# A change to a kernel

A Trainium2 kernel in raw Bass. Each change is traced through the code before it is run; then its result is given, and at the end why.

## The inputs

From the reference program:

~~~python
D_MODEL = 1024
BATCH = 1
SEQ = 256
DEPTH = 2
N_EVEN = (DEPTH + 1) // 2
N_ODD = DEPTH // 2
D_PLE = 256
D_FF = 2816
EPS = 1e-6
N_NORMS = 5
NEG_BIG = -1e30
F_MIN = 1e-6
LB_MAX = 0.999
A_HEADS = 8
A_HEAD_DIM = 64
A_WIDTH = A_HEADS * A_HEAD_DIM
A_CHUNK = 128
B_HEADS = 4
B_KEY_DIM = 128
B_VAL_DIM = 128
B_KW = B_HEADS * B_KEY_DIM
B_VW = B_HEADS * B_VAL_DIM
B_CHUNK = 64
EVEN_IN = 2 * A_WIDTH + 2 * B_KW + 2 * B_VW
EVEN_OUT = A_WIDTH + B_VW
C_HEADS = 8
C_NOPE = 128
C_ROPE = 64
C_V = 128
C_QK = C_NOPE + C_ROPE
Q_LORA = 384
KV_LORA = 256
ODD_IN = Q_LORA + KV_LORA + C_ROPE
ATTN_BLOCK = 128
ROPE_THETA = 10000.0
ATTN_SCALE = C_QK ** -0.5
DEPTH_2 = 1
ATTN_HEADS = 6
ATTN_HEAD_DIM = 64
ATTN_WIDTH = ATTN_HEADS * ATTN_HEAD_DIM
MOBA_BLOCK = 256
MOBA_TOPK = 3
MOBA_QUERY_CHUNK = 64
SSD_HEADS = 6
SSD_HEAD_DIM = 64
SSD_WIDTH = SSD_HEADS * SSD_HEAD_DIM
SSD_GROUPS = 2
SSD_STATE = 128
SSD_CONV = 4
SSD_CHUNK = 128
XBC_WIDTH = SSD_WIDTH + 2 * SSD_GROUPS * SSD_STATE
def setup_inputs(seed=0):
    out = dict(first_inputs(seed))
    for name, value in second_inputs(seed + 1).items():
        if name != "x":
            out[name + "_2"] = value
    return out
def setup_inputs(seed=0):
    import zlib
    import numpy as np
    out = dict(_drawn_inputs(seed))
    spreads = {}
    factors = {'gmlp_v_norm': 8.0,
     'gmlp_b_s': 8.0,
     'hgrn_out_norm': 8.0,
     'mla_q_a_norm': 8.0,
     'mla_kv_a_norm': 8.0,
     'mla_q_norm': 8.0,
     'mla_k_norm': 8.0,
     'conv_b_2': 7.12,
     'd_skip_2': 23.657,
     'ssd_norm_2': 15.111,
     'norm_ffn_2': 2.918,
     'norm_mix_2': 3.086,
     'dt_bias_2': 2.812,
     'a_log_2': 3.428,
     'pool_scale_2': 8.0}
    for name, (base, spread) in spreads.items():
        noise = np.random.default_rng([zlib.crc32(name.encode()), seed]).standard_normal(out[name].shape)
        drawn = base * np.exp(spread * noise) if base else spread * noise
        out[name] = __import__('jax').numpy.asarray(drawn.astype(out[name].dtype))
    for name, factor in factors.items():
        out[name] = (out[name] * factor).astype(out[name].dtype)
    return out
~~~

## The kernel

This version passes the check below. Parts that the changes do not touch are left out, as marked.

~~~python
import math
from contextlib import ExitStack
import concourse.bass as bass
from concourse import mybir
class Steps:
    def __init__(self, sem, names, calls=1):
        self.sem, self.names, self.calls, self.said = sem, names, calls, 0
    def after(self, name, call=0):
        return call * len(self.names) + self.names.index(name) + 1
    def done(self, instruction, name, call=0):
        self.said += 1
        assert self.said == self.after(name, call), (name, self.names[(self.said - 1) % len(self.names)])
        instruction.then_inc(self.sem, 1)
def build_block(nc, io, out):
    f32, f32r, i32 = mybir.dt.float32, mybir.dt.float32r, mybir.dt.int32
    ALU, ACT, AX = mybir.AluOpType, mybir.ActivationFunctionType, mybir.AxisListType
    P = 128
    T, D = io["x"].shape[1:]
    TT = T // P
    KT = D // P
# ... lines 21 to 28 left out
    PLAN = ["ffn", "even", "ffn", "ple", "ffn", "mla", "ffn", "ple", "hybrid", "ffn"]
# ... lines 30 to 48 left out
    with ExitStack() as stack:
# ... lines 50 to 59 left out
        hth = sb("hth", [P, KT, T], f32r)
        htl = sb("htl", [P, KT, T], f32r)
# ... lines 62 to 99 left out
        def bank(b, w=512):
            return ps[:, b, 0:w]
# ... lines 102 to 107 left out
        weights_used = sem("weights_used")
# ... lines 109 to 115 left out
        x_ready = sem("x_ready")
        half_ready = sem("half_ready")
# ... lines 118 to 171 left out
        def split_high(act, n):
            if n < 2:
                act.wait_ge(first_loaded[n], 32)
                nc.scalar.activation(first_part(wh, n, 0), first_part(raw, n, 0), ACT.Copy).then_inc(first_high, 1)
                act.wait_ge(raw_loaded[n], 32)
                nc.scalar.activation(first_part(wh, n, 1), first_part(raw, n, 1), ACT.Copy).then_inc(high_ready, 1)
# ... lines 178 to 206 left out
        def product(o, xh, xl, a, b, first, last):
            nc.tensor.matmul(o, xh, b, start=first, stop=False)
            nc.tensor.matmul(o, xh, a, start=False, stop=False)
            return nc.tensor.matmul(o, xl, a, start=False, stop=last)
        def by_rows(outs, k, n, kk, w, first, last, off=0, cols_n=None):
            c = cols_n or w
            a, b = wh[:, n % RING, kk * w + off:kk * w + off + c], wl[:, n % RING, kk * w + off:kk * w + off + c]
            for tt in range(TT):
                m = product(outs[tt], hth[:, k, tt * P:(tt + 1) * P], htl[:, k, tt * P:(tt + 1) * P], a, b, first, last)
            return m
        def by_columns(o, k, n, kk, w, off, first, last):
            c = kk * w + off
            a, b = high_of(n)[:, c:c + P], low_of(n)[:, c:c + P]
            nc.tensor.matmul(o, b, hth[:, k, :], start=first, stop=False)
            nc.tensor.matmul(o, a, hth[:, k, :], start=False, stop=False)
            return nc.tensor.matmul(o, a, htl[:, k, :], start=False, stop=last)
        def project_out(pe, s, c, n, by_halves=True, rest=None, order=(0, 1, 2, 3)):
            for j in range(4):
# ... lines 225 to 229 left out
                for i, (kk, half, tt) in enumerate(pieces):
                    k, at = 2 * order[j] + kk, kk * D + half * 512
                    m = product(bank(4 + 2 * tt + half), hth[:, k, tt * P:(tt + 1) * P], htl[:, k, tt * P:(tt + 1) * P],
                                wh[:, (n + j) % RING, at:at + 512], wl[:, (n + j) % RING, at:at + 512], j + kk == 0, j + kk == 4)
                    if j == 3 and i == 3:
                        m.then_inc(half_ready if by_halves else tile_ready, 1)
# ... lines 236 to 276 left out
        def turn_x(pe, s, b, to):
            if s == 0:
                pe.wait_ge(x_loaded, 16 * TT)
            else:
                pe.wait_ge(x_ready, 4 * (s - 1) + (3 + b // 2 if PLAN[s - 1] == "ple" else 2 * (b // 2 + 1)))
            turn_bank(b, KT, x, to)
        def turn_act(act, s, c, n_k, gain=None, banks=(0, 1, 2, 3), dst=None, part=None, order=(0, 1, 2, 3)):
            dst = hth if dst is None else dst
            for i in range(*(part or (0, (n_k + 1) // 2))):
                b = order[i]
                act.wait_ge(turned, bank_base[s][c] + i + 1)
                for k in range(2 * b, min(2 * b + 2, n_k)):
                    o = (k % 2) * T
                    g = 1.0 if gain is None else cols[:, gain + k:gain + k + 1]
                    m = nc.scalar.activation(dst[:, k, :], ps[:, banks[b], o:o + T], ACT.Copy, scale=g)
                m.then_inc(cols_high, 1)
        def turn_dve(dve, s, c, n_k, gain=None, banks=(0, 1, 2, 3), dst=None, dst_h=None, part=None, order=(0, 1, 2, 3)):
            dst = htl if dst is None else dst
            dst_h = hth if dst_h is None else dst_h
            for i in range(*(part or (0, (n_k + 1) // 2))):
                b = order[i]
                dve.wait_ge(cols_high, bank_base[s][c] + i + 1)
                for k in range(2 * b, min(2 * b + 2, n_k)):
                    o = (k % 2) * T
                    g = 1.0 if gain is None else cols[:, gain + k:gain + k + 1]
                    m = nc.vector.scalar_tensor_tensor(out=dst[:, k, :], in0=ps[:, banks[b], o:o + T], scalar=g,
                                                       in1=dst_h[:, k, :].bitcast(f32), op0=ALU.mult, op1=ALU.subtract)
                m.then_inc(cols_low, 1)
# ... lines 305 to 310 left out
        def turn_tile(pe, s, tt, u):
            pe.wait_ge(x_ready, 4 * (s - 1) + 2 * tt + u + 1)
# ... lines 313 to 315 left out
        def tile_act(act, s, tt, u, gain):
            act.wait_ge(turned, bank_base[s][0] + 2 * tt + u + 1)
            for k in range(4 * u, 4 * u + 4):
                m = nc.scalar.activation(hth[:, k, tt * P:(tt + 1) * P], tile_turned(tt, u, k), ACT.Copy,
                                         scale=cols[:, gain + k:gain + k + 1])
# ... lines 321 to 323 left out
        def tile_dve(dve, s, tt, u, gain):
            for k in range(4 * u, 4 * u + 4):
# ... lines 326 to 329 left out
                m = nc.vector.scalar_tensor_tensor(out=htl[:, k, tt * P:(tt + 1) * P], in0=tile_turned(tt, u, k),
                                                   scalar=cols[:, gain + k:gain + k + 1], in1=hth[:, k, tt * P:(tt + 1) * P].bitcast(f32),
# ... lines 332 to 342 left out
        def norm_act(act, s, gain, banks=(0, 1, 2, 3)):
            if s == 0:
                turn_act(act, s, 0, KT, gain, banks, part=(0, 1))
                act_ahead.through(act, 0)
                turn_act(act, s, 0, KT, gain, banks, part=(1, 3))
                act_ahead.through(act, 1)
                turn_act(act, s, 0, KT, gain, banks, part=(3, 4))
            elif gain is not None:
                turn_act(act, s, 0, KT, gain, banks, part=(0, 2))
                act_ahead.through(act, base[s] + 1)
                turn_act(act, s, 0, KT, gain, banks, part=(2, 4))
            if s == 0:
                act.wait_ge(x_loaded, 16 * TT)
            else:
                act.wait_ge(x_ready, 4 * s)
# ... lines 358 to 360 left out
        def norm_tiles_act(act, s, gain):
            for u in range(2):
                tile_act(act, s, 1, u, gain)
            nc.scalar.activation(xn[:, 1, :], x[:, 1, :], ACT.Square, scale=1 / math.sqrt(D),
                                 accum_out=mean_sq[:, 1:2]).then_inc(sq_ready, 1)
        def norm_pool(pool, s):
            for tt in range(TT):
                pool.wait_ge(sq_ready, TT * s + tt + 1)
# ... lines 369 to 374 stand in the diff
                dve_ahead.through(dve, 0)
                turn_dve(dve, s, 0, KT, gain, banks, part=(1, 3))
# ... lines 377 to 383 stand in the diff
            eng.wait_ge(rstd_ready, TT * (s + 1))
        def rms_diagonals(dve, s, r):
            rms(dve, s)
# ... lines 387 to 398 left out
        def add_result(dve, s, scale):
            following = base[s] + SLOTS_OF[PLAN[s]]
            dve_ahead.through(dve, following)
            for half in range(2):
                if half == 0:
                    dve.wait_ge(half_ready, len([p for p in PLAN[:s] if p != "ple"]) + 1)
                else:
                    dve.wait_ge(weights_used, base[s] + SLOTS_OF[PLAN[s]])
                for tt in range(TT):
# ... lines 408 to 413 stand in the diff
            d = w_down.rearrange("(k p) n -> p k n", p=P)
            def gate_up(slot, half, c0):
                v = raw_view(slot, 4, 2 * HC)
# ... lines 417 to 421 left out
            for j in range(2):
                if n == 0:
                    for i, (part, loaded) in enumerate(((slice(0, 2), first_loaded[j]), (slice(2, 4), raw_loaded[j]))):
                        for dst, src in gate_up(j, j, 0):
                            sp.dma_start(dst[:, part, :], src[:, part, :]).then_inc(loaded, 16)
# ... lines 427 to 439 left out
        def ffn_pe(pe, n, s, f):
            def gate_up(place, k, b=0):
                m = by_rows([bank(b), bank(b + 1)], k, place, k % 4, 2 * HC, k == 0, k == KT - 1)
                if k % 4 == 3:
                    m.then_inc(weights_used, 1)
            def down(place, first, last, halfway=None):
# ... lines 446 to 449 left out
                for i, (kk, tt, half) in enumerate(pieces):
                    at = kk * D + half * 512
                    m = product(bank(4 + 2 * tt + half), h[:, tt, kk * P:(kk + 1) * P], l[:, tt, kk * P:(kk + 1) * P],
# ... lines 453 to 456 left out
                    elif last and i == 3:
                        m.then_inc(half_ready, 1)
# ... lines 459 to 461 left out
            def turn_product(b=2):
                for tt in range(TT):
                    for kk in range(2):
                        at = tt * HC + kk * P
# ... lines 466 to 473 stand in the diff
                for b in range(4):
                    if s == 0 and b % 2 == 0:
                        for _ in range(8 if b == 0 else 0):
# ... lines 477 to 483 left out
                    if b == 0 and s > 0:
                        turn_x(pe, s, 2, FFN_BANKS[2])
                        turn_x(pe, s, 3, FFN_BANKS[3])
            def first_by_tiles(pe):
                for tt in range(TT):
                    for u in range(2):
                        take_slot(pe, n + u)
                        for kk in range(4):
                            k, at = 4 * u + kk, kk * 2 * HC
                            tile_by(pe, s, tt, k)
                            m = product(bank(tt), hth[:, k, tt * P:(tt + 1) * P], htl[:, k, tt * P:(tt + 1) * P],
                                        high_of(n + u)[:, at:at + 2 * HC], low_of(n + u)[:, at:at + 2 * HC], k == 0, k == KT - 1)
# ... lines 496 to 543 left out
        def ffn_act(act, n, s, f):
# ... lines 545 to 555 left out
            def high(c):
                act.wait_ge(blocks_moved, c * 16 + f * (NCH - 2) * 16)
                nc.scalar.activation(prod_tiles(prod_h), moved_tiles, ACT.Copy).then_inc(prod_high, 1)
            def high_turned(i, b, to):
                act.wait_ge(prod_turned, 2 * f + i)
                nc.scalar.activation(to[:, :, :], bank(b).rearrange("p (t k) -> p t k", t=TT), ACT.Copy)\
                  .then_inc(prod_high, 1)
            def split(c, j):
# ... lines 564 to 566 left out
                nc.scalar.activation(wh[:, r, :], raw[:, r, :], ACT.Copy).then_inc(high_ready, 1)
            if after_ple(s):
                norm_tiles_act(act, s, FFN_GAIN[f])
            else:
                norm_act(act, s, FFN_GAIN[f], FFN_BANKS)
# ... lines 572 to 598 left out
            if s + 1 in ple_of:
                turn_act(act, s + 1, 0, 2, dst=p_high, banks=(3,))
            act_ahead.before(act, n + FFN_SLOTS - 1)
        def ffn_dve(dve, n, s, f):
# ... lines 603 to 612 left out
            def low(c):
                dve.wait_ge(prod_high, c + (f * NCH + 1))
                nc.vector.tensor_tensor(prod_tiles(prod_l), moved_tiles, prod_tiles(prod_h).bitcast(f32),
                                        ALU.subtract).then_inc(prod_low, 1)
# ... lines 617 to 625 left out
            if after_ple(s):
                for u in range(2):
                    tile_dve(dve, s, 1, u, FFN_GAIN[f])
            else:
                norm_dve(dve, s, FFN_GAIN[f], FFN_BANKS)
# ... lines 631 to 656 left out
        FFN_BANKS = (2, 3, 4, 6)
# ... lines 658 to 660 left out
        FFN_GAIN = [GAINS, GAINS + 2 * KT, GAINS + 5 * KT, GAINS + 7 * KT, FFN2]
        fs = {s: PLAN[:s].count("ffn") for s in range(len(PLAN))}
# ... lines 663 to 742 left out
        def ple_act(act, s, l):
# ... lines 744 to 751 left out
            def part(tt, half):
# ... lines 753 to 760 left out
            def squares(tt, half):
                act.wait_ge(ple_vector.sem, ple_vector.after(f"product{tt}{half}", l))
# ... lines 763 to 791 left out
        def ple_dve(dve, s, l):
# ... lines 793 to 801 left out
            def gain(tt):
                for half in range(2):
                    o = slice(half * 512, (half + 1) * 512)
                    dve.wait_ge(ple_vector.sem, ple_vector.after(f"product{tt}{half}", l))
                    ple_vector.done(nc.vector.tensor_tensor(gained[:, tt, o], xn[:, tt, o], gain_row[:, o], ALU.mult), f"gained{tt}{half}", l)
            def add(tt):
                dve.wait_ge(ple_rstd.sem, ple_rstd.after(f"rstd{tt}", l))
                dve.wait_ge(ple_vector.sem, ple_vector.after(f"gained{tt}1", l))
                for half in range(2):
                    o = slice(half * 512, (half + 1) * 512)
                    nc.vector.scalar_tensor_tensor(out=x[:, tt, o], in0=gained[:, tt, o], scalar=ple_rs[:, tt:tt + 1],
                                                   in1=x[:, tt, o], op0=ALU.mult, op1=ALU.add).then_inc(x_ready, 1)
# ... lines 814 to 896 left out
        def even_pe(pe, s):
# ... lines 898 to 909 left out
            for b in range(4):
                turn_x(pe, s, b, b)
# ... lines 912 to 957 left out
            def under_g(k):
# ... lines 959 to 967 left out
                if k == 5:
# ... lines 969 to 971 left out
                    turn_bank(0, KT, xn, TURN_BANKS[0])
                    turn_bank(1, KT, xn, TURN_BANKS[1])
# ... lines 974 to 992 left out
            def out_piece(k, tt, half):
                r, at = (n + 12 + k // 2) % RING, (k % 2) * D + half * 512
                return product(bank(4 + 2 * tt + half), hth[:, k, tt * P:(tt + 1) * P], htl[:, k, tt * P:(tt + 1) * P],
                               wh[:, r, at:at + 512], wl[:, r, at:at + 512], k == 0, k == KT - 1)
# ... lines 997 to 1000 left out
            out_piece(0, 0, 0)
            turned_by(pe, s, 1, 2)
            out_piece(0, 0, 1)
            output(1)
            pe.wait_ge(EV_ACT.sem, EV_ACT.after("g"))
            for tt, k in ((1, 0), (0, 1), (1, 1)):
                for half in range(2):
                    m = out_piece(k, tt, half)
            m.then_inc(weights_used, 1)
            for j in range(1, 4):
                take_slot(pe, n + 12 + j)
                turned_by(pe, s, 1, j + 1)
                pieces = [(kk, half, tt) for kk in range(2) for half in range(2) for tt in range(TT)]
# ... lines 1014 to 1019 stand in the diff
                        turn_bank(2, KT, xn, TURN_BANKS[2])
                        turn_bank(3, KT, xn, TURN_BANKS[3])
                    if j == 3 and i == 3:
                        m.then_inc(half_ready, 1)
                m.then_inc(weights_used, 1)
        def even_act(act, s):
            n = base[s]
            act.wait_ge(x_ready, 4 * (s - 1))
            act.dma_start(e_w, io["gmlp_w_s"][0].rearrange("h t s -> t h s")).then_inc(w_loaded, 16)
            norm_act(act, s, GAINS + KT)
# ... lines 1030 to 1050 left out
            EV_ACT.done(scaled_rows(e_v, 4, ACT.Copy), "v")
# ... lines 1052 to 1055 left out
            EV_ACT.done(nc.scalar.activation(e_wt, ps[:, 2:4, :], ACT.Copy), "w_cols")
            act_ahead.through(act, n + 10)
            act.wait_ge(EV_PE.sem, EV_PE.after("keys_turned"))
            EV_ACT.done(nc.scalar.activation(e_keys, ps[:, 1:3, :], ACT.Copy), "keys")
# ... lines 1060 to 1063 left out
            turn_act(act, s, 1, KT, part=(0, 2), banks=TURN_BANKS)
# ... lines 1065 to 1067 left out
            for tt in range(TT):
                act.wait_ge(EV_PE.sem, EV_PE.after(f"o{tt}"))
                EV_ACT.done(nc.scalar.activation(e_o[:, tt, :], bank(2 + tt), ACT.Copy), f"o_copied{tt}")
# ... lines 1071 to 1074 left out
            turn_act(act, s, 1, KT, part=(2, 4), banks=TURN_BANKS)
# ... lines 1076 to 1096 left out
        def even_dve(dve, s):
            n = base[s]
            norm_dve(dve, s, GAINS + KT)
# ... lines 1100 to 1213 left out
        MH, NOPE, ROPE, QL, KVL = 8, 128, 64, 384, 256
# ... lines 1215 to 1221 left out
        m_krot = ar(TT * MH * ROPE, "p (t h d) -> p t h d", t=TT, h=MH)
        m_v = ar(TT * MH * NOPE, "p (t h d) -> p t h d", t=TT, h=MH)
        m_qt = ar(MH * T, "p (h t) -> p h t", h=MH)
        m_kt = ar(MH * T, "p (h t) -> p h t", h=MH)
        m_qrt = ar(MH // 2 * T, "p (h t) -> p h t", h=MH // 2)
        m_krt = ar(MH // 2 * T, "p (h t) -> p h t", h=MH // 2)
# ... lines 1228 to 1234 left out
        m_ss = ar(2 * TT * MH, "p (a t h) -> p a t h", a=2, t=TT)
        m_rs = ar(2 * TT * MH, "p (a t h) -> p a t h", a=2, t=TT)
# ... lines 1237 to 1245 left out
        m_ksq = xn[:, :, :].rearrange("p t (h d) -> p t h d", h=MH)
        ML_PE = Steps(sem("mla_pe"), ["k_turned0", "k_rope_turned0", "q_turned0", "scores0", "scores1", "q_turned1", "k_turned1",
# ... lines 1248 to 1250 left out
                      + [v for h in range(3, MH) for v in [f"turned{h}", f"rows_turned{h - 1}"] + [f"scores{h + 2}"] * (h + 2 < MH)
                         + [f"output{h}"]] + [f"rows_turned{MH - 1}"])
        ML_ACT = Steps(sem("mla_act"), ["sin", "c0", "c_sq_q", "c1", "c_sq_kv", "q0", "q_sq0", "k0", "k_sq0", "v0", "v1", "q1", "k_sq1",
                                        "q_sq1", "k_cols0", "q_cols0", "q2", "q_sq2", "q_cols1", "probs0", "q3", "probs1", "columns0",
                                        "k_cols1", "q_cols2", "q_cols3", "columns1", "row_high0", "probs2", "q_sq3"]
                       + [v for h in range(2, MH) for v in [f"columns{h}", f"row_high{h - 1}"] + [f"probs{h + 1}"] * (h + 1 < MH)]
                       + [f"row_high{MH - 1}"])
        ML_DVE = Steps(sem("mla_dve"), ["angles", "k_rotated", "q_rope0", "q_squares0", "k_squares0", "k_scaled0", "k_rope0", "k1",
# ... lines 1259 to 1262 left out
                       + [v for h in range(3, MH) for v in [f"row_low{h - 1}"] + [f"max{h + 2}"] * (h + 2 < MH) + [f"rows{h}"]]
                       + [f"row_low{MH - 1}"])
# ... lines 1265 to 1284 left out
        def mla_pe(pe, s):
# ... lines 1286 to 1290 left out
            for b in range(4):
                turn_x(pe, s, b, b)
            rows_product(pe, n, [bank(4), bank(5)], first_of=s)
            take_slot(pe, n + 2)
            for k in range(KT):
                m = by_rows([bank(6, 192), bank(7, 192)], k, n + 2, k, 192, k == 0, k == KT - 1)
# ... lines 1297 to 1324 left out
            def turn_k(g, banks, rope_bank):
                after_dve(f"k_scaled{g}")
                for h in range(4 * g, 4 * g + 4):
                    for tt in range(TT):
                        at = (h % 2) * T + tt * P
                        m = nc.tensor.transpose(ps[:, banks[h % 4 // 2], at:at + P], m_k[:, tt, h, :], ident[:, :])
# ... lines 1331 to 1376 left out
                m = nc.tensor.matmul(ps[:, 1, P:2 * P], m_probs_t[:, 2 * P:3 * P], m_v[:, 1, h, :], start=False, stop=True)
                ML_PE.done(m, f"output{h}")
            def turn_rows(h):
                after_dve(f"rows{h}")
# ... lines 1381 to 1399 stand in the diff
            after_act("q1")
            q_product(2, n + 7)
            after_act("q_cols0")
# ... lines 1403 to 1422 left out
            for h in range(2, MH):
# ... lines 1424 to 1427 left out
                else:
                    turn_rows(h - 1)
                    if h + 2 < MH:
                        scores(h + 2)
                out_product(h - 2, 0)
# ... lines 1433 to 1441 stand in the diff
                act.wait_ge(ML_PE.sem, ML_PE.after(name))
            norm_act(act, s, GAINS + (5 + 1) * KT)
            rms(act, s)
# ... lines 1445 to 1448 left out
            ML_ACT.done(scaled_rows(m_c[:, :, 0:512], 4, ACT.Copy), "c0")
            turn_act(act, s, 1, 5, QA, banks=(0, 1, 6), part=(0, 2))
# ... lines 1451 to 1459 left out
            scaled_rows(m_c[:, :, 512:640], 6, ACT.Copy, 128)
            for tt in range(TT):
                m = nc.scalar.activation(m_kr[:, tt, :], ps[:, 6 + tt, 128:192], ACT.Copy, scale=rstd[:, tt:tt + 1])
# ... lines 1463 to 1466 left out
            turn_act(act, s, 1, 5, QA, banks=(0, 1, 6), part=(2, 3))
            def q_rows(c):
                act.wait_ge(weights_used, n + 4 if c == 0 else n + 6 + c)
                for tt in range(TT):
                    m = nc.scalar.activation(m_q[:, tt, 2 * c:2 * c + 2, :], ps[:, Q_BANKS[c] + tt, 0:384].rearrange("p (h d) -> p h d", h=2),
                                             ACT.Copy, scale=m_crs[:, tt:tt + 1])
# ... lines 1473 to 1487 left out
            for tt in range(TT):
                m = nc.scalar.activation(m_k[:, tt, 0:4, :], kv(0)[:, tt, :, 0:NOPE], ACT.Copy, scale=m_crs[:, TT + tt:TT + tt + 1])
# ... lines 1490 to 1492 left out
            for tt in range(TT):
                m = nc.scalar.activation(m_v[:, tt, 0:4, :], kv(0)[:, tt, :, NOPE:2 * NOPE], ACT.Copy, scale=m_crs[:, TT + tt:TT + tt + 1])
# ... lines 1495 to 1497 left out
            for dst, part in ((m_k, slice(0, NOPE)), (m_v, slice(NOPE, 2 * NOPE))):
                m = nc.scalar.activation(dst[:, 0, 4:8, :], kv(4)[:, 0, :, part], ACT.Copy, scale=m_crs[:, TT:TT + 1])
# ... lines 1500 to 1506 left out
            def k_cols(g, b0, b1):
                after_pe(f"k_turned{g}")
                for j, b in enumerate((b0, b1)):
                    m = nc.scalar.activation(m_kt[:, 4 * g + 2 * j:4 * g + 2 * j + 2, :].rearrange("p h t -> p (h t)"), bank(b), ACT.Copy,
                                             scale=cols[:, KN:KN + 1])
                ML_ACT.done(m, f"k_cols{g}")
            def q_cols(c, b):
                after_pe(f"q_turned{min(c, 2)}")
                ML_ACT.done(nc.scalar.activation(m_qt[:, 2 * c:2 * c + 2, :].rearrange("p h t -> p (h t)"), bank(b), ACT.Copy,
# ... lines 1516 to 1522 left out
            def columns(h):
# ... lines 1524 to 1526 left out
                ML_ACT.done(nc.scalar.activation(m_probs_t, bank(0, 3 * P), ACT.Copy), f"columns{h}")
            def row_high(h):
                after_pe(f"rows_turned{h}")
                ML_ACT.done(nc.scalar.activation(hth[:, h, :], ps[:, 1, T:2 * T], ACT.Copy), f"row_high{h}")
# ... lines 1531 to 1548 left out
            for h in range(2, MH):
                columns(h)
                row_high(h - 1)
                if h + 1 < MH:
# ... lines 1553 to 1556 left out
            row_high(MH - 1)
# ... lines 1558 to 1580 left out
        def mla_dve(dve, s):
# ... lines 1582 to 1586 left out
            norm_dve(dve, s, GAINS + (5 + 1) * KT)
# ... lines 1588 to 1597 left out
            rest, part = 2 * math.pi, 6.28125
            for _ in range(3):
                dve_link(dve, nc.vector.scalar_tensor_tensor(out=m_ang, in0=m_n, scalar=-part, in1=m_ang, op0=ALU.mult, op1=ALU.add))
                rest -= part
                part = math.ldexp(round(math.ldexp(rest, 20)), -20) if _ == 0 else rest
# ... lines 1603 to 1718 left out
            for h in range(3, MH):
                row_low(h - 1)
                if h + 2 < MH:
# ... lines 1722 to 1726 left out
            row_low(MH - 1)
# ... lines 1728 to 1773 left out
        HA_ACT = Steps(sem("hyb_attn_act"), ["probs0", "columns0", "probs1", "columns1", "probs2", "columns2", "row_high0", "probs3",
                                             "columns3", "probs4", "columns4", "row_high1", "probs5", "columns5", "ssd_high",
                                             "rest_high"])
        HA_DVE = Steps(sem("hyb_attn_dve"), ["max0", "max1", "max2", "rows0", "max3", "rows1", "y_squares", "max4", "row_low0", "rows2",
                                             "max5", "rows3", "row_low1", "rows4", "y_rows", "rows5", "ssd_low", "rest_low"])
# ... lines 1779 to 1789 left out
        def hybrid_pe(pe, s):
            n = base[s]
            for b in range(4):
                turn_x(pe, s, b, b)
# ... lines 1794 to 1846 left out
            def turn_qk(ks, banks, name):
                for i, k in enumerate(ks):
                    for tt in range(TT):
                        at = (i % 2) * T + tt * P
                        m = nc.tensor.transpose(ps[:, banks[i // 2], at:at + P], h_u[:, tt, k * P:(k + 1) * P], ident[:, :])
# ... lines 1852 to 1874 left out
            turn_qk((4, 5), (2,), "k_turned")
            pe.wait_ge(HY_DVE.sem, HY_DVE.after("pool_low"))
            for g in range(SG):
                c = slice(g * SR * SD, (g + 1) * SR * SD)
# ... lines 1879 to 1887 stand in the diff
            def attn_scores(h):
                for qt in range(TT):
                    c0, w = qt * P, (qt + 1) * P
                    m = nc.tensor.matmul(ps[:, h % 2, c0:c0 + w], hyb_q(h, 0)[:, qt * P:(qt + 1) * P], hyb_q(h, 1)[:, 0:w],
                                         start=True, stop=True)
                HA_PE.done(m, f"scores{h}")
            def attn_turn(h):
                pe.wait_ge(HA_ACT.sem, HA_ACT.after(f"probs{h}"))
# ... lines 1896 to 1898 left out
            def attn_output(h):
                pe.wait_ge(HA_ACT.sem, HA_ACT.after(f"columns{h}"))
                if h in (2, 4):
                    pe.wait_ge(HA_DVE.sem, HA_DVE.after(f"row_low{h // 2 - 1}"))
                elif h > 0:
                    pe.wait_ge(HA_DVE.sem, HA_DVE.after(f"rows{h - 1}"))
# ... lines 1905 to 1911 left out
            def attn_rows(j):
                pe.wait_ge(HA_DVE.sem, HA_DVE.after(f"rows{2 * j + 1}"))
# ... lines 1914 to 1918 left out
            out_piece(6, 0)
# ... lines 1920 to 1923 left out
            out_piece(6, 1)
            attn_turn(0)
            attn_scores(2)
            out_piece(7, 0)
# ... lines 1928 to 1934 left out
            out_piece(7, 1).then_inc(weights_used, 1)
# ... lines 1936 to 1939 left out
            out_piece(0, 0)
# ... lines 1941 to 1943 left out
            out_piece(0, 1)
            attn_output(4)
            attn_turn(5)
            out_piece(1, 0)
            attn_output(5)
            pe.wait_ge(HA_DVE.sem, HA_DVE.after("y_rows"))
            HA_PE.done(turn_rows((4, 5), 0), "ssd_turned")
            out_piece(1, 1).then_inc(weights_used, 1)
            pe.wait_ge(HA_DVE.sem, HA_DVE.after("rows5"))
            HA_PE.done(turn_rows((2, 3), 1), "rest_turned")
            pe.wait_ge(HA_DVE.sem, HA_DVE.after("ssd_low"))
            take_slot(pe, n + 14)
            for k in (4, 5):
                for half in range(2):
                    m = out_piece(k, half)
# ... lines 1959 to 1970 stand in the diff
            HY_ACT.done(nc.scalar.activation(h_ea, a_log[:, :], ACT.Exp), "ea")
            rms(act, s)
            act_ahead.before(act, n + 5)
            act.wait_ge(weights_used, n + 6)
            for tt in range(TT):
                m = nc.scalar.activation(h_prow[:, tt, :], ps[:, 4 + tt, SH:SH + HC], ACT.Copy, scale=rstd[:, tt:tt + 1])
# ... lines 1977 to 1984 left out
            HY_ACT.done(scaled_rows(h_u[:, :, 1024:1536], 0, ACT.Copy), "u2")
# ... lines 1986 to 1988 left out
            nc.scalar.activation(h_xs, ps[:, 2:4, 0:3 * P], ACT.Copy)
            HY_ACT.done(nc.scalar.activation(h_b, ps[:, 2:4, 3 * P:4 * P], ACT.Copy), "xs_rows")
# ... lines 1991 to 1994 left out
            HY_ACT.done(scaled_rows(h_u[:, :, 0:512], 4, ACT.Copy), "u0")
# ... lines 1996 to 2001 left out
            HY_ACT.done(nc.scalar.activation(h_qkt[:, 0:4, :], ps[:, 0:2, :], ACT.Copy), "qk_cols")
            act.wait_ge(weights_used, n + 12)
            HY_ACT.done(scaled_rows(h_u[:, :, 512:1024], 6, ACT.Copy), "u1")
            act.wait_ge(HY_PE.sem, HY_PE.after("pool_turned"))
            HY_ACT.done(nc.scalar.activation(hth[:, 6:8, :].rearrange("p k t -> p (k t)"), bank(3), ACT.Copy), "pool_high")
            act.wait_ge(HY_PE.sem, HY_PE.after("k_turned"))
            HY_ACT.done(nc.scalar.activation(h_qkt[:, 4:6, :].rearrange("p k t -> p (k t)"), bank(2), ACT.Copy), "k_cols")
            act_ahead.through(act, n + 14)
            def probs(h):
                act.wait_ge(HA_DVE.sem, HA_DVE.after(f"max{h}"))
# ... lines 2012 to 2014 left out
                HA_ACT.done(m, f"probs{h}")
            def columns(h):
                act.wait_ge(HA_PE.sem, HA_PE.after(f"turned{h}"))
                HA_ACT.done(nc.scalar.activation(h_probs_t[h % 2], bank(2, 3 * P), ACT.Copy), f"columns{h}")
            def row_high(j):
                act.wait_ge(HA_PE.sem, HA_PE.after(f"rows_turned{j}"))
                HA_ACT.done(nc.scalar.activation(hth[:, j, :], ps[:, 3, T:2 * T], ACT.Copy), f"row_high{j}")
            probs(0)
            for h in range(GH):
                columns(h)
                if h in (2, 4):
                    row_high(h // 2 - 1)
                if h + 1 < GH:
                    probs(h + 1)
                if h == 3:
                    act_ahead.through(act, n + 15)
            act.wait_ge(HA_PE.sem, HA_PE.after("ssd_turned"))
            HA_ACT.done(nc.scalar.activation(hth[:, 4:6, :].rearrange("p k t -> p (k t)"), bank(0), ACT.Copy), "ssd_high")
            act.wait_ge(HA_PE.sem, HA_PE.after("rest_turned"))
            HA_ACT.done(nc.scalar.activation(hth[:, 2:4, :].rearrange("p k t -> p (k t)"), bank(1), ACT.Copy), "rest_high")
            act_ahead.before(act, n + 15)
        def hybrid_pool(pool, s):
            pool_link(pool, nc.gpsimd.memset(h_pw, 0.0))
            for b in range(2):
                pool.dma_start(h_pw[64 * b:64 * b + 64, :, 64 * b:64 * b + 64],
                               io["pool_w_2"][0].rearrange("(a b) c d -> b c a d", b=2)[b]).then_inc(pw_loaded, 16)
# ... lines 2041 to 2058 left out
            pool.wait_ge(HA_DVE.sem, HA_DVE.after("y_squares"))
            pool_link(pool, nc.gpsimd.tensor_scalar(h_yss, h_yss, 1.0 / (SR * SD), EPS, ALU.mult, ALU.add))
            HY_POOL.done(nc.gpsimd.tensor_tensor(h_yrs, h_yss, minus_half[:, 0:4], ALU.pow), "y_rstd")
        def hybrid_dve(dve, s):
# ... lines 2063 to 2161 left out
            def low(k, n_k, src):
                return nc.vector.tensor_tensor(htl[:, k:k + n_k, :].rearrange("p k t -> p (k t)"), src,
                                               hth[:, k:k + n_k, :].bitcast(f32).rearrange("p k t -> p (k t)"), ALU.subtract)
            dve.wait_ge(HY_ACT.sem, HY_ACT.after("pool_high"))
            HY_DVE.done(low(6, 2, bank(3)), "pool_low")
# ... lines 2167 to 2173 left out
            def maxima(h):
# ... lines 2175 to 2183 left out
                HA_DVE.done(nc.vector.tensor_reduce(sm[:, 1:2], pr[:, P:3 * P], AX.X, ALU.max, negate=True), f"max{h}")
            def rows(h):
# ... lines 2186 to 2191 left out
                HA_DVE.done(m, f"rows{h}")
            def row_low(j):
                dve.wait_ge(HA_ACT.sem, HA_ACT.after(f"row_high{j}"))
                HA_DVE.done(low(j, 1, ps[:, 3, T:2 * T]), f"row_low{j}")
# ... lines 2196 to 2206 left out
            HA_DVE.done(nc.vector.tensor_reduce(h_yss, h_ysq.rearrange("p t n -> p (t n)").rearrange("p (n d) -> p n d", d=SR * SD),
# ... lines 2208 to 2218 left out
            HA_DVE.done(nc.vector.tensor_tensor(xn[:, :, 384:768].rearrange("p t (g d) -> p t g d", g=SG),
                                                h_y.rearrange("p t (g d) -> p t g d", g=SG),
                                                repeated(h_yrs.rearrange("p (t g) -> p t g", t=TT), 3, SR * SD), ALU.mult), "y_rows")
            rows(5)
            dve_ahead.through(dve, n + 15)
            dve.wait_ge(HA_ACT.sem, HA_ACT.after("ssd_high"))
            HA_DVE.done(low(4, 2, bank(0)), "ssd_low")
            dve.wait_ge(HA_ACT.sem, HA_ACT.after("rest_high"))
            HA_DVE.done(low(2, 2, bank(1)), "rest_low")
            add_result(dve, s, 1.0)
        def skip(y, xs):
            for tt in range(TT):
                m = nc.vector.tensor_tensor(y[:, tt * SH:(tt + 1) * SH, :], xs[:, tt * SH:(tt + 1) * SH, :],
                                            repeated(d_skip[:, :], 2, SD), ALU.mult)
            return m
# ... lines 2234 to 2257 left out
        def final_dve(dve):
# ... lines 2259 to 2270 left out
            dve.wait_ge(gain_loaded, 16 * (PLAN.count("ple") + 1))
# ... lines 2272 to 2291 left out
        def _(sp):
            for tt in range(TT):
                sp.dma_start(x[:, tt, :], io["x"][0, tt * P:(tt + 1) * P, :]).then_inc(x_loaded, 16)
            for s, name in enumerate(PLAN):
                n, f = base[s], fs[s]
# ... lines 2297 to 2302 left out
                if name == "ple":
                    ple_load(sp, s, ples[s])
                if name == "ffn":
# ... lines 2306 to 2316 left out
        def _(pool):
# ... lines 2318 to 2325 left out
            for s, name in enumerate(PLAN):
# ... lines 2327 to 2335 left out
                if name == "ple":
# ... lines 2337 to 2339 left out
        def _(act):
            load_rows(act, PARAM_ROWS)
            act.wait_ge(cols_turned, 1)
            nc.scalar.activation(cols[:, :], ps[:, 3, 0:ROWS_A], ACT.Copy).then_inc(cols_ready, 1)
            nc.scalar.activation(conv_cols[:, :], ps[:, 3, P:P + ROWS_B], ACT.Copy).then_inc(cols_ready, 1)
# ... lines 2345 to 2347 left out
            for s, name in enumerate(PLAN):
# ... lines 2349 to 2351 left out
                    mla_act(act, s)
                if name == "hybrid":
                    hybrid_act(act, s)
                if name == "ple":
                    ple_act(act, s, ples[s])
                if name == "ffn":
                    if s == len(PLAN) - 1:
                        act.wait_ge(x_ready, 4 * s)
                        act.dma_start(gain_row[:, :], io["norm_final_2"].rearrange("(o n) -> o n", o=1).partition_broadcast(P))\
                           .then_inc(gain_loaded, 16)
                    ffn_act(act, base[s], s, fs[s])
            final_act(act)
        @block.vector
        def _(dve):
            dve.wait_ge(cols_ready, 2)
# ... lines 2367 to 2374 left out
            for s, name in enumerate(PLAN):
# ... lines 2376 to 2383 left out
                if name == "ple":
                    ple_dve(dve, s, ples[s])
                if name == "ffn":
                    ffn_dve(dve, base[s], s, fs[s])
            final_dve(dve)
        @block.tensor
        def _(pe):
# ... lines 2391 to 2397 left out
            for s, name in enumerate(PLAN):
# ... lines 2399 to 2404 left out
                if name == "ple":
                    ple_pe(pe, s, ples[s])
                if name == "ffn":
                    ffn_pe(pe, base[s], s, fs[s])
# ... lines 2409 to 2427 left out
~~~

## The check

Each version is built for the chip and then run in the instruction-level simulator with its race detector on. The run must end, and the outputs must be finite and agree with the reference within bounds. A version can fail by a data race, a semaphore race, a deadlock, NaN or inf, wrong values, a read of memory that it has not written, or a refusal by the build. The simulator fills memory that was never written with NaN and refuses most reads of bytes that still belong to an earlier tile.

## Change 1, to the kernel above

~~~diff
--- before.py
+++ after.py
@@ -369,6 +369,12 @@
                 pool_link(pool, nc.gpsimd.tensor_scalar(mean_sq[:, tt:tt + 1], mean_sq[:, tt:tt + 1], EPS, None, ALU.add))
                 nc.gpsimd.tensor_tensor(rstd[:, tt:tt + 1], mean_sq[:, tt:tt + 1], minus_half[:, 0:1], ALU.pow)\
                   .then_inc(rstd_ready, 1)
+        def turned_ahead(s):
+            return 0 < s < len(PLAN) and PLAN[s] == "ffn" and PLAN[s - 1] != "ple"
+        def turn_ahead(pe, s):
+            if turned_ahead(s):
+                for b in range(2):
+                    turn_x(pe, s, b, FFN_BANKS[b])
         def norm_dve(dve, s, gain, banks=(0, 1, 2, 3)):
             if s == 0:
                 turn_dve(dve, s, 0, KT, gain, banks, part=(0, 1))
@@ -377,7 +383,8 @@
                 dve_ahead.through(dve, 1)
                 turn_dve(dve, s, 0, KT, gain, banks, part=(3, 4))
             else:
-                turn_dve(dve, s, 0, KT, gain, banks, part=(0, 2))
+                if not turned_ahead(s):
+                    turn_dve(dve, s, 0, KT, gain, banks, part=(0, 2))
                 dve_ahead.through(dve, base[s] + 1)
                 turn_dve(dve, s, 0, KT, gain, banks, part=(2, 4))
         def rms(eng, s):
@@ -408,6 +415,8 @@
                     a = x[:, tt, half * 512:(half + 1) * 512]
                     nc.vector.scalar_tensor_tensor(out=a, in0=bank(4 + 2 * tt + half), scalar=scale, in1=a,
                                                    op0=ALU.mult, op1=ALU.add).then_inc(x_ready, 1)
+                if half == 0 and turned_ahead(s + 1):
+                    turn_dve(dve, s + 1, 0, KT, FFN_GAIN[fs[s + 1]], FFN_BANKS, part=(0, 2))
         def ffn_load(sp, n, w_gate, w_up, w_down):
             g = w_gate.rearrange("(k p) n -> p k n", p=P)
             u = w_up.rearrange("(k p) n -> p k n", p=P)
@@ -466,8 +475,9 @@
                         m = nc.tensor.transpose(ps[:, b, at:at + P], prod[:, tt, kk * P:(kk + 1) * P], ident[:, :])
                 m.then_inc(prod_turned, 1)
             def first_by_features(pe):
-                turn_x(pe, s, 0, FFN_BANKS[0])
-                turn_x(pe, s, 1, FFN_BANKS[1])
+                if not turned_ahead(s):
+                    turn_x(pe, s, 0, FFN_BANKS[0])
+                    turn_x(pe, s, 1, FFN_BANKS[1])
                 if s == 0:
                     turn_x(pe, s, 2, FFN_BANKS[2])
                     turn_x(pe, s, 3, FFN_BANKS[3])
@@ -1014,6 +1024,8 @@
                 if j == 3:
                     pieces.sort(key=lambda v: v[1])
                 for i, (kk, half, tt) in enumerate(pieces):
+                    if j == 3 and i == 7:
+                        turn_ahead(pe, s + 1)
                     m = out_piece(2 * j + kk, tt, half)
                     if j == 1 and i == 3:
                         pe.wait_ge(rows_ready, TT * (call_base[s][1] + 1))
@@ -1381,19 +1393,19 @@
                 for tt in range(TT):
                     m = nc.tensor.transpose(ps[:, 1, T + tt * P:T + (tt + 1) * P], xn[:, tt, h * P:(h + 1) * P], ident[:, :])
                 ML_PE.done(m, f"rows_turned{h}")
-            def out_product(h, half):
+            def out_product(h, half, tts=range(TT)):
                 place = n + 9 + h // 2
                 if half == 0:
                     after_dve(f"row_low{h}")
                     if h % 2 == 0:
                         take_slot(pe, place)
                 at = (h % 2) * D + half * 512
-                for tt in range(TT):
+                for tt in tts:
                     m = product(bank(4 + 2 * tt + half), hth[:, h, tt * P:(tt + 1) * P], htl[:, h, tt * P:(tt + 1) * P],
                                 wh[:, place % RING, at:at + 512], wl[:, place % RING, at:at + 512], h == 0, h == MH - 1)
                 if h == MH - 1 and half == 0:
                     m.then_inc(half_ready, 1)
-                if h % 2 == 1 and half == 1:
+                if h % 2 == 1 and half == 1 and tts[-1] == TT - 1:
                     m.then_inc(weights_used, 1)
             turn_k(0, (2, 3), 4)
             turn_q(0, (5,), 6)
@@ -1433,9 +1445,13 @@
                 output(h)
                 out_product(h - 2, 1)
             turn_rows(MH - 1)
-            for h in (MH - 2, MH - 1):
-                out_product(h, 0)
-                out_product(h, 1)
+            out_product(MH - 2, 0)
+            out_product(MH - 2, 1, (0,))
+            out_product(MH - 1, 0)
+            out_product(MH - 2, 1, (1,))
+            out_product(MH - 1, 1, (0,))
+            turn_ahead(pe, s + 1)
+            out_product(MH - 1, 1, (1,))
         def mla_act(act, s):
             n = base[s]
             def after_pe(name):
@@ -1879,9 +1895,9 @@
                 m = nc.tensor.matmul(ps[:, 3, c], h_c[:, 5 + g, P:T], h_state[:, c], start=True, stop=True)
             HY_PE.done(m, "y")
             OUT_PLACE = {k: n + 12 + OUT_ORDER.index(k // 2) for k in range(KT)}
-            def out_piece(k, half):
+            def out_piece(k, half, tts=range(TT)):
                 at, r = (k % 2) * D + half * 512, OUT_PLACE[k] % RING
-                for tt in range(TT):
+                for tt in tts:
                     m = product(bank(4 + 2 * tt + half), hth[:, k, tt * P:(tt + 1) * P], htl[:, k, tt * P:(tt + 1) * P],
                                 wh[:, r, at:at + 512], wl[:, r, at:at + 512], k == 6, k == 3)
                 return m
@@ -1959,12 +1975,12 @@
             m.then_inc(weights_used, 1)
             pe.wait_ge(HA_DVE.sem, HA_DVE.after("rest_low"))
             take_slot(pe, n + 15)
-            for half in range(2):
-                for k in (2, 3):
-                    m = out_piece(k, half)
-                if half == 0:
-                    m.then_inc(half_ready, 1)
-            m.then_inc(weights_used, 1)
+            out_piece(2, 0)
+            out_piece(3, 0).then_inc(half_ready, 1)
+            out_piece(2, 1)
+            out_piece(3, 1, (0,))
+            turn_ahead(pe, s + 1)
+            out_piece(3, 1, (1,)).then_inc(weights_used, 1)
         def hybrid_act(act, s):
             n = base[s]
             norm_act(act, s, MIX2)
~~~

### Trace

1. The hunks in order.
 - `turned_ahead(s)` and `turn_ahead(pe, s)` are new. They name an ffn block not preceded by a ple, and turn x banks b=0,1 into `FFN_BANKS[0..1]` = PSUM 2 and 3.
 - `norm_dve` skips `part=(0, 2)` for such a block.
 - `add_result` runs that part for block s+1 between half 0 and half 1. It reads PSUM 2,3 and `hth`, writes `htl[:, 0:4]`, waits `cols_high` and increments `cols_low`.
 - `first_by_features` skips the two `turn_x` calls.
 - `even_pe` calls `turn_ahead` before piece i=7 of j=3.
 - mla `out_product` takes `tts`, and its tail is reordered.
 - hybrid `out_piece` takes `tts`, and its tail is reordered with `turn_ahead` before `out_piece(3, 1, (1,))`.

2. Which blocks change? PLAN is 0 ffn, 1 even, 2 ffn, 3 ple, 4 ffn, 5 mla, 6 ffn, 7 ple, 8 hybrid, 9 ffn. `turned_ahead` is true for 2, 6 and 9. Block 4 follows a ple, block 0 fails `0 < s`, and `turned_ahead(10)` fails `s < len(PLAN)` before any index. The producers are blocks 1, 5 and 8, one per edited tail.

3. Can PE turn before x is ready? `turn_x` for block s, b=0 or 1, waits `x_ready` at `4 * (s - 1) + 2`. For block 2 that is 6. Block 0 gives 4 and block 1's half 0 gives two more, one per tt. Columns 0:512 are k=0..3, exactly what b=0,1 turn. For block 6 the value is 22, for block 9 it is 34. Each is reached by half 0 of `add_result`, which waits only `half_ready` and the weights ahead. PE has issued the `half_ready` matmul before `turn_ahead` in all three tails, so this link closes.

4. Even tail. After the sort by half, i=0..3 have half 0, and i=4..7 are (0,1,0), (0,1,1), (1,1,0), (1,1,1). The half signal is at i=3 and the turn comes before i=7. The last product reads k=7 only, while ACT's ahead part writes `hth` k=0..3. Earlier matmuls complete first, since the Trainium skill's TensorE page says matmuls start and complete in program order. The index range separates the last piece from ACT's and DVE's writes.

5. Mla tail. The order is (6, half 0, both), (6, half 1, tt 0), (7, half 0, both), (6, half 1, tt 1), (7, half 1, tt 0), turn, (7, half 1, tt 1).
 - Are banks 4 and 6 complete at `half_ready`? Both k=6 and k=7 half 0 are issued by then.
 - `take_slot` runs once, for h=6 half 0.
 - `weights_used` needs `tts[-1] == TT - 1`. The call with (0,) gives 0 and adds nothing; the call with (1,) adds one. h=6 is even and adds none.
 - Each output bank sees k=6 before k=7, with stop on k=7.
 - The last product reads `hth[:, 7]`, outside 0..3.
 The counts are the same as before the change.

6. Hybrid tail. The old order per half was k=2, then k=3, and the new order keeps it. `half_ready` follows (3, 0) and `weights_used` follows the last. The remaining product after the turn is `out_piece(3, 1, (1,))`, which reads `hth[:, 3, 128:256]` and `htl[:, 3, 128:256]`. ACT's part (0, 2) of block 9 writes `hth[:, 2, :]` and `hth[:, 3, :]` once `turned` reaches the second bank. That is the buffer still to be read, unlike in steps 4 and 5. Is there anything that holds ACT back? ACT's own program between `hybrid_act` and `norm_act` of block 9 has to be read.

7. ACT's loop has, for ffn:
 `if s == len(PLAN) - 1:`
 `act.wait_ge(x_ready, 4 * s)`
 followed by the load of `gain_row`, and only then `ffn_act(...)`. For s = 9 the wait is `x_ready >= 36`. After half 0 of block 8, `x_ready` is 4*8 + 2 = 34. The value 36 needs both half 1 updates of block 8.

8. DVE in `add_result(dve, 8, 1.0)`: half 0 issues two updates, giving 34. Then `turned_ahead(9)` is true and `turn_dve(dve, 9, 0, KT, ..., part=(0, 2))` begins with `dve.wait_ge(cols_high, bank_base[9][0] + 0 + 1)`. `cols_high` is incremented at the end of each bank in ACT's `turn_act`, and the increment for block 9's first bank comes from `norm_act` inside `ffn_act(…, 9, …)`. That stands behind the wait for 36 on ACT's in-order stream.

9. Does another path reach either value? The other `x_ready` increments printed are in ple's `add`, for blocks 3 and 7, already counted in the 32 of blocks 0..7: two tt times two halves each. PE adds none. `tile_act` belongs to blocks following a ple, so it cannot supply block 9's count. PE finishes its turn at 34, issues the last piece, and cannot help, because DVE is stopped before half 1. The cycle is closed: DVE waits for ACT's `cols_high`, and ACT waits for DVE's `x_ready` 36. Before the change, DVE ran half 1 without needing `cols_high`, so 36 arrived.

10. Do blocks 2 and 6 have the same ACT wait? The `s == len(PLAN) - 1` guard limits it to block 9. `norm_act` for them runs `turn_act(... part=(0, 2))` first and puts `act.wait_ge(x_ready, 4 * s)` after all four banks. That later wait comes after DVE has been released. ACT's part (2, 4) waits for banks that `first_by_features` turns once `x_ready` reaches 4*s, and DVE's half 1 needs only `weights_used`. No cycle shows there. The bodies of `take_slot` and the ahead splitters are left out.

11. The race suspicion of step 6 resolves through the same wait: ACT cannot write `hth[:, 3]` for block 9, since 36 requires `weights_used` after the last piece. The overlap therefore does not occur in this version. Banks 2 and 3 in hybrid were last used by attention: `columns(5)` reads bank 2, and PE waits on `rows5`, which comes after it in the attention chain. `row_low1` is waited for before `attn_output(4)`.

12. Weighing. The circular wait at the hybrid to final ffn boundary is on every schedule, as each wait sits in a fixed engine stream. The tails for blocks 1 and 5 look sound in the printed lines. The hth overlap in hybrid is masked by the very wait that closes the cycle. The forecast is a hang with DVE on `cols_high` and ACT on `x_ready` 36.

Verdict before the run: it deadlocks (chance of passing: 4 in 100).

### Result

The version deadlocked.

~~~text
DeadlockException: Deadlock detected!
simulate(): machine quiescent with 59 timeline(s) still parked — deadlock:
  core 0 I-1836: parked on SemWait { wait: SyncWait { sync_type: semaphore, id: 117, ant_name: Some("x_ready"), wait_mode: sem_ge_imm, wait_value: Some(36), wait_reg: None }, receive_overhead_ns: 4 }
  core 0 I-3178: parked on SemWait { wait: SyncWait { sync_type: semaphore, id: 124, ant_name: Some("cols_high"), wait_mode: sem_ge_imm, wait_value: Some(46), wait_reg: None }, receive_overhead_ns: 7 }
  core 0 I-7116: parked on SemWait { wait: SyncWait { sync_type: semaphore, id: 125, ant_name: Some("cols_low"), wait_mode: sem_ge_imm, wait_value: Some(46), wait_reg: None }, receive_overhead_ns: 29 }
[cut]
~~~

## Trying a fix

Steps 7 to 9 found this fault: the `x_ready` line with 36 is the ACT wait before the `gain_row` load, and the `cols_high` line with 46 fits DVE's first wait of block 9; the rest is cut. Here the load is put behind the turns. Freed, ACT meets step 6's overlap on `hth[:, 3]`, so the hybrid turn is put after the last piece.

~~~diff
--- before.py
+++ after.py
@@ -580,4 +580,7 @@
             else:
                 norm_act(act, s, FFN_GAIN[f], FFN_BANKS)
+                if s == len(PLAN) - 1:
+                    act.dma_start(gain_row[:, :], io["norm_final_2"].rearrange("(o n) -> o n", o=1).partition_broadcast(P))\
+                       .then_inc(gain_loaded, 16)
             if s + 1 in ple_of:
                 ple_fetch(act, ple_of[s + 1])
@@ -1980,6 +1983,6 @@
             out_piece(2, 1)
             out_piece(3, 1, (0,))
+            out_piece(3, 1, (1,)).then_inc(weights_used, 1)
             turn_ahead(pe, s + 1)
-            out_piece(3, 1, (1,)).then_inc(weights_used, 1)
         def hybrid_act(act, s):
             n = base[s]
@@ -2372,8 +2375,4 @@
                     ple_act(act, s, ples[s])
                 if name == "ffn":
-                    if s == len(PLAN) - 1:
-                        act.wait_ge(x_ready, 4 * s)
-                        act.dma_start(gain_row[:, :], io["norm_final_2"].rearrange("(o n) -> o n", o=1).partition_broadcast(P))\
-                           .then_inc(gain_loaded, 16)
                     ffn_act(act, base[s], s, fs[s])
             final_act(act)
~~~

ACT reaches the turns of block 9 with `x_ready` at 34, so DVE gets `cols_high` and can issue half 1. `norm_act` still waits for 36 before the `gain_row` load, so the load keeps its order and count. The transposes now follow the last reads of `hth[:, 3]` and `htl[:, 3]` on PE, and `turned` carries that order to ACT, then DVE. What remains is a left-out line in `ffn_act` or in the attention's use of banks 2 and 3. Chance of passing: 88 in 100.

The patched version passed the check.

The run confirms that the circular wait is gone and that no race is reported; the patched version was not run on a chip. The patch cures the fault. It gives up the overlap of the hybrid turn with the last piece. For b=0 that is more order than needed, since ACT then writes columns 0 and 1 and the piece reads column 3; only the turn of b=1 has to follow it. No run tested that hunk alone.

## Why change 1 failed

Each engine's stream stops at its waits, so a wait placed between an engine's own two updates must not depend on an engine that first needs the second update. Before the change no such wait stood between the halves of `add_result`.

The second rule concerns `hth`: where `turned` is all that holds a write back, the write is ordered after the PE reads issued before that transpose and not after later ones. Before the change the turns of block 9 followed all of block 8's output products.

These are semaphore waits of the program itself, so a chip would hang too (not run).

The trace in hindsight. The deciding steps are 7, 8 and 9, and the parked waits bear them out. Recounted, 6, 22 and 34 for the turns hold, as do the four updates per block.

The overlap named in steps 6 and 11 follows from the printed lines once ACT no longer waits for the whole block before its turns. The patched version avoids it by issuing the last piece first. That a version with only the `gain_row` load moved would race was not run. Step 10 leaves the unprinted `take_slot` and ahead splitters aside, and step 11's bank order rests partly on left-out attention lines.

To carry over. When work for the next block is moved ahead into the middle of the current block's final update, check every wait on the partner engine between the two blocks, including guarded ones for the last block. Where such a wait is moved or lowered, check which late reads it had been protecting.
